# A change to a kernel

A Trainium2 kernel in Tile. Each change is traced through the code before it is run; then its result is given, and at the end why.

## The inputs

From the reference program:

~~~python
D_MODEL = 1024
BATCH = 1
SEQ = 1024
DEPTH = 1
HEAD_DIM = 64
MIX_WIDTH = D_MODEL
ATTN_WIDTH = MIX_WIDTH // 2
FOURIER_WIDTH = MIX_WIDTH - ATTN_WIDTH
N_FOURIER_GROUPS = FOURIER_WIDTH // HEAD_DIM
N_Q_HEADS = ATTN_WIDTH // HEAD_DIM
Q_PER_KV = 4
N_KV_HEADS = N_Q_HEADS // Q_PER_KV
KV_WIDTH = N_KV_HEADS * HEAD_DIM
IN_PROJ_WIDTH = FOURIER_WIDTH + ATTN_WIDTH + 2 * KV_WIDTH
WINDOW = 128
BLOCK = 128
N_BUCKETS = 32
MAX_DISTANCE = 128
N_EXPERTS = 16
CAPACITY_FACTOR = 2
D_EXPERT = 1024
N_ADA = 6
EPS = 1e-6
kernel_name = "hybrid_fourier_window_gqa_ec_moe_block"
_drawn_inputs = setup_inputs
def setup_inputs(seed: int = 0) -> dict:
    key = jax.random.key(seed)
    ks = jax.random.split(key, 18)
    f32 = jnp.float32
    nrm = lambda k, shape, s: jax.random.normal(k, shape, f32) * s
    L, D = DEPTH, D_MODEL
    return {
        "x": nrm(ks[0], (BATCH, SEQ, D), 1.0),
        "c": nrm(ks[1], (BATCH, D), 1.0),
        "rel_bias": nrm(ks[2], (N_BUCKETS, N_Q_HEADS), 0.5),
        "w_ada": nrm(ks[3], (L, D, N_ADA * D), 0.5 * D ** -0.5),
        "b_ada": nrm(ks[4], (L, N_ADA * D), 0.02),
        "norm_mix_g": 1.0 + nrm(ks[5], (L, D), 0.02),
        "norm_ffn_g": 1.0 + nrm(ks[6], (L, D), 0.02),
        "w_in": nrm(ks[7], (L, D, IN_PROJ_WIDTH), D ** -0.5),
        "w_fourier": nrm(ks[8], (L, N_FOURIER_GROUPS, HEAD_DIM, HEAD_DIM), HEAD_DIM ** -0.5),
        "b_fourier": nrm(ks[9], (L, N_FOURIER_GROUPS, HEAD_DIM), 0.02),
        "q_norm_g": 1.0 + nrm(ks[10], (L, HEAD_DIM), 0.02),
        "k_norm_g": 1.0 + nrm(ks[11], (L, HEAD_DIM), 0.02),
        "sink": nrm(ks[12], (L, N_Q_HEADS), 1.0),
        "w_out": nrm(ks[13], (L, MIX_WIDTH, D), MIX_WIDTH ** -0.5),
        "w_router": nrm(ks[14], (L, D, N_EXPERTS), D ** -0.5),
        "w_gate": nrm(ks[15], (L, N_EXPERTS, D, D_EXPERT), D ** -0.5),
        "w_up": nrm(ks[16], (L, N_EXPERTS, D, D_EXPERT), D ** -0.5),
        "w_down": nrm(ks[17], (L, N_EXPERTS, D_EXPERT, D), D_EXPERT ** -0.5),
    }
def setup_inputs(seed=0):
    import zlib
    import numpy as np
    out = dict(_drawn_inputs(seed))
    spreads = {}
    factors = {'rel_bias': 4.848,
     'b_ada': 3.583,
     'norm_mix_g': 8.0,
     'norm_ffn_g': 8.0,
     'b_fourier': 8.0,
     'q_norm_g': 8.0,
     'k_norm_g': 8.0,
     'sink': 8.0}
    for name, (base, spread) in spreads.items():
        noise = np.random.default_rng([zlib.crc32(name.encode()), seed]).standard_normal(out[name].shape)
        drawn = base * np.exp(spread * noise) if base else spread * noise
        out[name] = __import__('jax').numpy.asarray(drawn.astype(out[name].dtype))
    for name, factor in factors.items():
        out[name] = (out[name] * factor).astype(out[name].dtype)
    return out
~~~

## The kernel

This version passes the check below. Parts that the changes do not touch are left out, as marked.

~~~python
import itertools
import math
from contextlib import ExitStack
import numpy as np
import concourse.bass as bass
import concourse.tile as tile
from concourse import mybir
from concourse._compat import with_exitstack
F32 = mybir.dt.float32
F32R = mybir.dt.float32r
BF = mybir.dt.bfloat16
I32 = mybir.dt.int32
AF = mybir.ActivationFunctionType
OP = mybir.AluOpType
AX = mybir.AxisListType
D = 1024
S = 1024
NT = 8
KC = 8
HD = 64
NH = 8
NE = 16
CAP = 128
EPS = 1e-6
NEG = -1.0e30
NOSYNC = mybir.DependencyInfo(mybir.DependencyClass.NoSync, mybir.DependencyReason.DATA)
PINNED = ("PE", "DVE", "Activation", "Pool", "SP")
RAW1, RAW2, RAW3 = 4, 5, 4
SCRATCH = 4096
WLO = (0, 768, 768, 1280, 768, 1280, 768, 768)
VR, SB, PB, WB, YB = 3, 9, 2, 4, 3
OLD = NT - 2
NSW, RATE0, RATE1, RATE2 = 5, 3.0, 2.0, 1.3
TK = 3
EARLY, LATER, HELD = (0, 1, 2, 3, 9, 10), (13, 14, 4, 5, 6, 7, 8), 11
@with_exitstack
def block_kernel(ctx: ExitStack, tc: tile.TileContext, t_in, out):
    nc = tc.nc
    PE, ACT, DVE, POOL, SP = nc.tensor, nc.scalar, nc.vector, nc.gpsimd, nc.sync
    x = t_in["x"][0]
    w_ada, b_ada = t_in["w_ada"][0], t_in["b_ada"]
    w_in, w_out = t_in["w_in"][0], t_in["w_out"][0]
    w_gate, w_up, w_down = t_in["w_gate"][0], t_in["w_up"][0], t_in["w_down"][0]
    out2 = out[0]
    def pool(name, bufs=1, space=None, **kw):
        if space is None:
            return tc.tile_pool(name=name, bufs=bufs, reuse_waits="tile", **kw)
        return tc.tile_pool(name=name, bufs=bufs, space=space, **kw)
    cst = ctx.enter_context(pool("cst"))
    dram = ctx.enter_context(pool("dram", space=bass.MemoryType.DRAM))
    ps = ctx.enter_context(pool("ps", bufs=2, space=bass.MemoryType.PSUM))
    raw1 = ctx.enter_context(pool("raw1", bufs=RAW1))
    def pt(name="pt"):
        return ps.tile([128, 512], F32, name=name, tag="pt", bufs=2)
    def banks(stack, name, **tags):
        p = stack.enter_context(pool(name, space=bass.MemoryType.PSUM))
        return [lambda t=t, n=n: p.tile([128, 512], F32, name=t, tag=t, bufs=n) for t, n in tags.items()]
    def mm3(o, lh, ll, rh, rl, start, stop):
        PE.matmul(o, lh, rh, start=start, stop=False)
        PE.matmul(o, ll, rh, start=False, stop=False)
        return PE.matmul(o, lh, rl, start=False, stop=stop)
    def split(hi, lo, src, eng=None):
        ACT.activation(hi, src, AF.Copy)
        return (eng or DVE).tensor_tensor(lo, src, hi.bitcast(F32), op=OP.subtract)
    def raw(shape):
        return raw1.tile(shape, F32, name="raw", tag="raw")
    ident = cst.tile([128, 128], F32, name="ident")
    c_t = cst.tile([128, 8], F32, name="c_t")
    c_act = cst.tile([128, 8], F32, name="c_act")
    cols = cst.tile([128, 4, 8], F32, name="cols")
    bshc, bscc, ng1c, bfc = (cols[:, i, :] for i in range(4))
    ones = cst.tile([128, 256], F32, name="ones")
    mhalf = cst.tile([128, 16], F32, name="mhalf")
    G1c = cst.tile([128, 8], F32, name="G1c")
    sh1c = cst.tile([128, 8], F32, name="sh1c")
    aff = cst.tile([128, NT, NE], F32, name="aff")
    bestw = cst.tile([128, 32], F32, name="best")
    best = bestw[:, :NE]
    bestT = cst.tile([16, 128], F32, name="bestT")
    SP.dma_start(c_t, t_in["c"].rearrange("b (p j) -> (b p) j", j=8))
    ACT.activation(c_act, c_t, AF.Silu)
    POOL.memset(ones, 1.0)
    POOL.memset(mhalf, -0.5)
    md = dram.tile([4, D], F32, name="md")
    ydf = dram.tile([NT, 128, 4, 128], F32, name="ydf")
    yda = [dram.tile([128, 4, 128], F32, name=f"yda{t}") for t in range(NT)]
    h2d = dram.tile([S, D], F32, name="h2d")
    def mac(acc, u, n, j0):
        for j in range(n):
            w = c_act[:, j0 + j:j0 + j + 1]
            if j0 + j == 0:
                DVE.tensor_scalar(acc, u[:, j, :], w, None, op0=OP.mult)
            else:
                DVE.scalar_tensor_tensor(acc, u[:, j, :], w, acc, op0=OP.mult, op1=OP.add)
    def traced():
        return len(nc.cur_bb.bb.instructions)
    def in_order(start, *engines):
        last = {}
        for i in list(nc.cur_bb.bb.instructions)[start:]:
            e = str(i.engine).split(".")[-1]
            if e in engines:
                if e in last:
                    tc.add_manual_dep(i, last[e].name, NOSYNC, reason="program order")
                last[e] = i
    def drain(g):
        for _ in g:
            pass
    def ada_row(acc, br, px, part, cc):
        col = part * 1024 + cc * 512
        for jh in range(2):
            u = raw([128, 4, 512])
            SP.dma_start(u, w_ada_v[:, jh * 4:jh * 4 + 4, col:col + 512])
            for j in (0, 2):
                mac(acc, u[:, j:j + 2], 2, jh * 4 + j)
                yield
        SP.dma_start(br, b_ada[:, col:col + 512])
        yield
        p = px()
        PE.matmul(p[0:1], ones[:, 0:1], acc, start=True, stop=True)
        DVE.tensor_tensor(br, p[0:1], br, op=OP.add)
        SP.dma_start(md[part - 2:part - 1, cc * 512:cc * 512 + 512], br)
    w_ada_v = w_ada.rearrange("(p j) c -> p j c", j=8)
    w_in_v = w_in.rearrange("(k p) c -> p k c", p=128)
    def rms(pool_, src, name, tag, bufs, eng=None):
        junk = pool_.tile([128, D], BF, name="junk", tag=tag, bufs=bufs)
        ss = pool_.tile([128, 1], F32, name=name + "s", bufs=3)
        ACT.activation(junk, src, AF.Square, accum_out=ss)
        (eng or DVE).tensor_scalar(ss, ss, 1.0 / D, EPS, op0=OP.mult, op1=OP.add)
        rs = pool_.tile([128, 1], F32, name=name + "r", bufs=3)
        POOL.tensor_tensor(rs, ss, mhalf[:, 0:1], op=OP.pow)
        return rs
    p_at, p_u, p_a, p_w, p_f, p_b, p_c = (ExitStack() for _ in range(7))
    at = p_at.enter_context(pool("at", side="right"))
    at0 = p_at.enter_context(pool("at0", side="right"))
    ust = p_u.enter_context(pool("ust", side="right"))
    pu, pv, px = banks(p_a, "psA", pu=4, pv=1, px=1)
    p1 = p_a.enter_context(pool("p1"))
    qn = [at0.tile([128, 512], F32, name=f"qn{t}") for t in range(2)]
    gg = at0.tile([128, 64], F32, name="gg")
    khi = at.tile([128, 2, S], F32R, name="khi")
    klo = at.tile([128, 2, S], F32R, name="klo")
    vf = at.tile([128, NT, 128], F32, name="vf")
    qn += [at.tile([128, 512], F32, name=f"qn{t}") for t in range(2, NT)]
    u_n = [ust.tile([128, 512], F32, name=f"un{t}") for t in range(4)]
    u_hi = ust.tile([128, 4, 512], F32, name="u_hi")
    u_n += [u_hi[:, t, :] for t in range(4)]
    xs = {}
    def stage():
        return p1.tile([128, 1280], F32, name="ws", bufs=2)
    def load_x(t):
        xs[t] = p1.tile([128, D], F32, name="xt", bufs=4)
        SP.dma_start(xs[t], x[t * 128:(t + 1) * 128, :])
    def norm_x(t):
        rs = rms(p1, xs[t], "x", tag="hf", bufs=2)
        ACT.activation(xs[t], xs[t], AF.Copy, scale=rs)
    halves = [((0,), 0, 8), ((1,), 0, 8)] + [((k, k + 1), j, 4) for k in (2, 4, 6) for j in (0, 4)]
    def load_mod(h):
        ks, j, n = halves[h]
        w = len(ks) * 128
        u = raw([128, n, 2, w])
        for i, part in enumerate((1, 0)):
            c0 = part * 1024 + ks[0] * 128
            SP.dma_start(u[:, :, i, :], w_ada_v[:, j:j + n, c0:c0 + w])
        mods[h] = u.rearrange("p j a c -> p j (a c)")
    def mod_mac(h):
        ks, j, n = halves[h]
        if j == 0:
            maccs[ks] = qn[4 + (0, 1, 2, 0, 3, 0, 0)[ks[0]]][:, :len(ks) * 256]
        mac(maccs[ks], mods.pop(h), n, j)
    def mod_sum(*ks):
        acc = maccs.pop(ks)
        mp = pt()
        for i in range(2 * len(ks)):
            PE.matmul(mp[:, 2 * i:2 * i + 2], acc[:, i * 128:i * 128 + 128], ones[:, 0:2], start=True, stop=True)
        msums[ks] = mp
    def mod_cols(*ks):
        mp = msums.pop(ks)
        n = len(ks)
        c = slice(ks[0], ks[0] + n)
        DVE.tensor_tensor(G1c[:, c], mp[:, 0:2 * n:2], bscc[:, c], op=OP.add)
        DVE.tensor_tensor(G1c[:, c], G1c[:, c], ng1c[:, c], op=OP.mult)
        DVE.tensor_tensor(sh1c[:, c], mp[:, 2 * n:4 * n:2], bshc[:, c], op=OP.add)
    def chunk(ts, kc0, nk):
        tp = pt()
        w = len(ts) * 128
        n = nk * w
        for a in range(nk):
            for s_, t in enumerate(ts):
                PE.transpose(tp[:, a * w + s_ * 128:a * w + s_ * 128 + 128],
                             xs[t][:, (kc0 + a) * 128:(kc0 + a + 1) * 128], ident)
        hf = p1.tile([128, 512], F32, name="hf", bufs=2)
        hi = p1.tile([128, 512], F32R, name="hh", bufs=3)
        lo = p1.tile([128, 512], F32R, name="hl", bufs=3)
        for a in range(nk):
            kc = kc0 + a
            ACT.activation(hf[:, a * w:a * w + w], tp[:, a * w:a * w + w], AF.Identity, scale=G1c[:, kc:kc + 1],
                           bias=sh1c[:, kc:kc + 1])
        split(hi[:, :n], lo[:, :n], hf[:, :n], POOL)
        return hi, lo
    px_ = [px]
    def qknorm(t, kk):
        q_n = qn[t]
        ACT.activation(sq[:, 512:], kk, AF.Square)
        ACT.activation(sq[:, :512], q_n, AF.Square)
        qs = ust.tile([128, 10], F32, name="qs", bufs=2)
        DVE.tensor_reduce(qs, sq.rearrange("p (h d) -> p h d", d=64), axis=AX.X, op=OP.add)
        DVE.tensor_scalar(qs, qs, 1.0 / HD, EPS, op0=OP.mult, op1=OP.add)
        qr = ust.tile([128, 10], F32, name="qr", bufs=2)
        POOL.tensor_tensor(qr, qs, mhalf[:, :10], op=OP.pow)
        yield
        yield
        qv = q_n.rearrange("p (h d) -> p h d", d=64)
        POOL.tensor_tensor(qv, qv, qr[:, :8, None].to_broadcast([128, 8, 64]), op=OP.mult)
        kv_ = kk.rearrange("p (h d) -> p h d", d=64)
        POOL.tensor_tensor(kv_, kv_, qr[:, 8:10, None].to_broadcast([128, 2, 64]), op=OP.mult)
        kd = ust.tile([128, 2, 2, 64], F32, name="kd", bufs=2)
        for dup in range(2):
            POOL.tensor_tensor(kd[:, :, dup, :], kv_, gg[:, None, :].to_broadcast([128, 2, 64]), op=OP.mult)
        yield
        yield
        yield
        yield
        p = px_[0]()
        for kv in range(2):
            PE.transpose(p[:, kv * 128:kv * 128 + 128], kd[:, kv].rearrange("p a d -> p (a d)"), ident)
        split(khi[:, :, t * 128:t * 128 + 128], klo[:, :, t * 128:t * 128 + 128],
              p[:, :256].rearrange("p (a b) -> p a b", b=128))
    def load_w(kc):
        r = u_hi.rearrange("p a b -> p (a b)")[:, :1280] if kc % 3 == 2 else stage()
        SP.dma_start(r, w_in_v[:, kc, :])
        return r
    def low_w(kc, r):
        c = WLO[kc]
        for eng, c0, c1 in ((POOL, 0, c), (DVE, c, 1280)):
            if c0 < c1:
                eng.tensor_tensor(w_l[kc][:, c0:c1], r[:, c0:c1], w_h[kc][:, c0:c1].bitcast(F32), op=OP.subtract)
    t0 = traced()
    mods, maccs, msums = {}, {}, {}
    load_mod(0)
    load_x(0)
    load_x(1)
    rows = p1.tile([32, 128], F32, name="rows")
    SP.dma_start(ident, t_in["k_ident"])
    SP.dma_start(rows[0:16], b_ada[:, 0:2048].rearrange("l (j p) -> (l j) p", p=128))
    SP.dma_start(rows[16:24], t_in["norm_mix_g"].rearrange("l (j p) -> (l j) p", p=128))
    SP.dma_start(rows[24:28], t_in["b_fourier"].rearrange("l (j a) d -> (l j) (a d)", a=2))
    wraw = {0: load_w(0)}
    load_mod(1)
    wraw[1] = load_w(1)
    load_mod(2)
    rb = p1.tile([32, 8], F32, name="rb")
    qg, kg = (p1.tile([128, 64], F32, name=n_) for n_ in ("qg", "kg"))
    w_h, w_l = [None] * 8, [None] * 8
    pw = p_w.enter_context(pool("pw"))
    for k in range(8):
        w_h[k], w_l[k] = ((pw if k < 4 else p1).tile([128, 1280], F32R, name=f"w{x}{k}") for x in "hl")
    rs0 = rms(p1, xs[0], "x", tag="hf", bufs=2, eng=POOL)
    rs1 = rms(p1, xs[1], "x", tag="hf", bufs=2, eng=POOL)
    mod_mac(0)
    load_mod(3)
    wraw[2] = load_w(2)
    mod_sum(0)
    p = pt()
    PE.transpose(p[:, :28], rows[:28], ident[:28, :28])
    DVE.tensor_copy(cols.rearrange("p a b -> p (a b)")[:, :28], p[:, :28])
    DVE.tensor_scalar(bscc, bscc, 1.0, None, op0=OP.add)
    for t, r in enumerate((rs0, rs1)):
        DVE.tensor_scalar(xs[t], xs[t], r, None, op0=OP.mult)
    mod_cols(0)
    bg, ada, dfts = [], [], []
    def bg_tick():
        for g in bg:
            next(g, None)
        if ada:
            next(ada[0], None)
    def ada_all():
        for part in (2, 4, 3, 5):
            for cc in range(2):
                yield from ada_row(racc, br[0:1], px, part, cc)
        dfts.append(raw([128, 4, 512]))
        r = raw([128, 768])
        dfts.extend([r[:, 0:512].rearrange("p (j c) -> p j c", j=2), r[:, None, 512:640], r[:, None, 640:768]])
        for i, r in enumerate(dfts):
            SP.dma_start(r, t_in[f"k_dft{i}"].rearrange("(j p) c -> p j c", p=128))
    def project(ts, kc, hs_, o):
        for l, r in ((0, w_h), (1, w_h), (0, w_l)):
            for s_ in range(len(ts)):
                lhs = hs_[l][:, o + s_ * 128:o + s_ * 128 + 128]
                for acc, c0, c1 in zip(accs[s_], (0, 512, 1024), (512, 1024, 1280)):
                    PE.matmul(acc[:, :c1 - c0], lhs, r[kc][:, c0:c1], start=(kc == 0 and l == 0 and r is w_h),
                              stop=(kc == 7 and r is w_l))
    def finish(s_, t):
        au, aq, ak = accs[s_]
        kk = ust.tile([128, 128], F32, name="kk", bufs=2)
        ACT.activation(u_n[t], au, AF.Copy)
        DVE.tensor_copy(qn[t], aq)
        ACT.activation(kk, ak[:, :128], AF.Copy)
        ACT.activation(vf[:, t, :], ak[:, 128:256], AF.Copy)
        bg.append(qknorm(t, kk))
    pair = (0, 1)
    accs = [[pu(), pu(), (pv, px)[s_]()] for s_ in pair]
    def take(k):
        r = wraw.pop(k)
        ACT.activation(w_h[k], r, AF.Copy)
        if WLO[k] == 1280:
            low_w(k, r)
            h = chunk(pair, k, 1)
        else:
            h = chunk(pair, k, 1)
            low_w(k, r)
        if k + 3 < 8:
            wraw[k + 3] = load_w(k + 3)
        hs[k] = h
    def column(h):
        mod_mac(h)
        if h + 3 < 8:
            load_mod(h + 3)
    def scales(*ks):
        mod_sum(*ks)
        mod_cols(*ks)
    hs = {}
    take(0)
    column(1)
    project(pair, 0, hs.pop(0), 0)
    column(2)
    scales(1)
    take(1)
    column(3)
    project(pair, 1, hs.pop(1), 0)
    scales(2, 3)
    take(2)
    column(4)
    take(3)
    column(5)
    project(pair, 2, hs.pop(2), 0)
    scales(4, 5)
    take(4)
    load_x(2)
    column(6)
    project(pair, 3, hs.pop(3), 0)
    take(5)
    column(7)
    load_x(3)
    project(pair, 4, hs.pop(4), 0)
    project(pair, 5, hs.pop(5), 0)
    scales(6, 7)
    take(6)
    norm_x(2)
    take(7)
    project(pair, 6, hs.pop(6), 0)
    nxt = chunk((2,), 0, 4)
    project(pair, 7, hs.pop(7), 0)
    in_order(t0, *PINNED)
    ws = [stage(), stage()]
    sq, racc = ws[0][:, :640], ws[0][:, 640:1152]
    br = ws[1][:, :512]
    for s_ in pair:
        finish(s_, s_)
    SP.dma_start(rb, t_in["rel_bias"])
    oh, brow = racc[0:32], br[0:8]
    SP.dma_start(oh, t_in["k_bucket"])
    SP.dma_start(brow, t_in["k_band"].to_broadcast([8, 512]))
# ... lines 363 to 365 left out
    bd = dram.tile([8, 512], F32, name="bd")
    bd2 = dram.tile([128, 8, 512], F32, name="bd2")
    pfs, dh, dl, folded = [], [], [], []
    def hilo(slot, r, eng=None):
        h = pfs[0].tile([128, 512], F32R, name=f"f{slot}h")
        l = pfs[0].tile([128, 512], F32R, name=f"f{slot}l")
        split(h, l, r, eng)
        return h, l
    def fold(slot, a, b, add=POOL, sub=DVE, low=DVE):
        r = pfs[0].tile([128, 512], F32, name="fd", tag="fd", bufs=2)
        sub.tensor_tensor(r, a, b, op=OP.subtract)
        add.tensor_tensor(a, a, b, op=OP.add)
        return hilo(slot, r, low)
    def basis(p, i, n, wid):
        dh.append(p.tile([128, n, wid], F32R, name=f"dh{i}"))
        dl.append(p.tile([128, n, wid], F32R, name=f"dl{i}"))
    def level0(j):
        split(dh[0][:, j], dl[0][:, j], dfts[0][:, j])
        folded.append(fold(j, u_n[j], u_n[j + 4]))
    seq = [(t, kc) for t in range(2, NT) for kc in (0, 4)]
# ... lines 386 to 426 left out
    bias = pb.tile([128, 8, 384], F32, name="bias")
    SP.dma_start(bias, bass.AP(tensor=bd2.tensor, offset=bd2.offset + 127,
                               ap=[[8 * 512 - 1, 128], [512, 8], [1, 384]]))
    sink = pb.tile([128, NH], F32, name="sink")
    SP.dma_start(sink, t_in["sink"].to_broadcast([128, NH]))
    vring = [(pb.tile([128, 320], F32R, name=f"vh{i}"), pb.tile([128, 320], F32R, name=f"vl{i}")) for i in range(VR)]
    vs = [vring[t % VR] for t in range(NT)]
    pj, lgb, ypb = banks(p_b, "psB", pj=2, lg=3, yp=1)
    def vprep(t):
        h, l = vs[t]
        hv, lv = (o[:, 64:320].rearrange("p (a b) -> p a b", b=128)[:, :, 0:64] for o in (h, l))
        split(hv, lv, vf[:, t, :].rearrange("p (a b) -> p a b", b=64))
    st = {}
    def fourier():
        cs = pf.tile([128, 2, 128], F32, name="cs")
        SP.dma_start(cs, t_in["k_cs"].rearrange("a p c -> p a c"))
        wf = pf.tile([128, 4, 128], F32, name="wf")
        Af = pf.tile([128, 4, 128], F32, name="Af")
# ... lines 445 to 448 left out
        zero2 = pf.tile([128, 2], F32, name="zero2")
        POOL.memset(zero2, 0.0)
        p512 = pf.tile([128, 4, 2], F32, name="p512")
# ... lines 452 to 468 left out
        ABh = pf.tile([128, 2, 4, 128], F32R, name="ABh")
        ABl = pf.tile([128, 2, 4, 128], F32R, name="ABl")
# ... lines 471 to 478 left out
        ph, pl = ([pf.tile([128, 2, 256], F32R, name=f"p2{x}{i}") for i in range(2)] for x in "hl")
        for o in ph + pl:
            DVE.tensor_copy(o[:, 1, 192:194], zero2)
        p1h = pfs[0].tile([128, 4, 512], F32R, name="p1h", tag="dh0")
        p1l = pfs[0].tile([128, 4, 512], F32R, name="p1l", tag="dl0")
        def lower(cc):
            b = lgb()
            for lev, off, wid, n in ((1, 0, 256, 2), (2, 256, 128, 1), (3, 384, 128, 1)):
                for j in range(n):
                    h, l = st[lev, j]
                    mm3(b[:, off:off + wid], h[:, cc * 128:cc * 128 + 128], l[:, cc * 128:cc * 128 + 128],
                        dh[lev][:, j, :], dl[lev][:, j, :], j == 0, j == n - 1)
            return b
        def spread(cc, b):
            h, l = ph[cc % 2], pl[cc % 2]
            ACT.activation(p512[:, cc, :], b[:, 448:449].to_broadcast([128, 2]), AF.Copy)
            for off, dst, wid in ((0, 0, 128), (256, 128, 64)):
                v = b[:, off:off + 2 * wid].rearrange("p (a b) -> p a b", a=2)
                split(h[:, :, dst:dst + wid], l[:, :, dst:dst + wid], v)
            split(h[:, 0, 192:256], l[:, 0, 192:256], b[:, 384:448])
            split(h[:, 1, 193:256], l[:, 1, 193:256], b[:, 449:512])
        def chan(cc):
            h, l = ph[cc % 2], pl[cc % 2]
            q = [pj(), pj()]
            for i in range(2):
                for off, hh, ll in ((0, p1h[:, cc, i * 256:i * 256 + 256], p1l[:, cc, i * 256:i * 256 + 256]),
                                    (256, h[:, i], l[:, i])):
                    mm3(q[i][:, off:off + 256], ABh[:, i, cc], ABl[:, i, cc], hh, ll, True, True)
            return q
        def combine(cc, qa, qb):
            ya = pfs[0].tile([128, 512], F32, name="ya", tag="fd", bufs=2)
# ... lines 510 to 522 left out
        for cc in (2, 3, 0, 1):
            split(p1h[:, cc], p1l[:, cc], b1[cc])
        spread(0, lower(0))
        nxt = lower(1)
        yield
        for cc in range(4):
# ... lines 529 to 536 left out
    def span(t):
        return [b for b in (t - 1, t, t + 1) if 0 <= b < NT]
    def qprep(t, kv):
        pq = pt()
        for hp in range(2):
            PE.transpose(pq[:, hp * 128:hp * 128 + 128], qn[t][:, (kv * 2 + hp) * 128:(kv * 2 + hp + 1) * 128], ident)
        qk = pb.tile([128, 2, 2, 128], F32R, name="qk", bufs=2)
        pqv = pq[:, :256].rearrange("p (a b) -> p a b", b=128)
        for par in range(2):
            hi_r = slice(par * 64, par * 64 + 64)
            lo_r = slice(64 - par * 64, 128 - par * 64)
            ACT.activation(qk[hi_r, :, par, :], pqv[hi_r], AF.Copy)
            DVE.tensor_tensor(qk[lo_r, :, par, :], pqv[hi_r], qk[hi_r, :, par, :].bitcast(F32), op=OP.subtract)
        qks[t, kv] = qk
    def front(t, kv):
# ... lines 552 to 554 left out
        j0 = k0 - (t - 1) * 128
        qk = qks.pop((t, kv))
        m = pb.tile([128, 4], F32, name="m", bufs=4)
        negm = pb.tile([128, 4], F32, name="negm", bufs=4)
        den = pb.tile([128, 4], F32, name="den", bufs=4)
        es = pb.tile([128, 4], F32, name="es", bufs=4)
        rin = pb.tile([128, 4], F32, name="rin", bufs=4)
        sk = sink[:, kv * 4:kv * 4 + 4]
        sbs = []
        for i in range(4):
# ... lines 565 to 567 left out
            sb = pb.tile([128, 384], F32, name="sb", bufs=SB)
# ... lines 569 to 574 left out
        DVE.tensor_tensor(es, sk, m, op=OP.subtract)
# ... lines 576 to 580 left out
        DVE.tensor_tensor(den, den, es, op=OP.add)
# ... lines 582 to 588 left out
    def back(t, kv):
# ... lines 590 to 592 left out
        def flip_p(bi):
            pp = pt()
            for s_, i in enumerate((0, 2, 1, 3)):
                PE.transpose(pp[:, s_ * 128:s_ * 128 + 128], sbs[i][:, bi * 128:bi * 128 + 128], ident)
            ph_ = pb.tile([128, 512], F32R, name="pth", bufs=PB)
            pl_ = pb.tile([128, 512], F32R, name="ptl", bufs=PB)
            split(ph_, pl_, pp)
            return ph_, pl_
        nxt = flip_p(0)
# ... lines 602 to 613 left out
        if po is None:
            ya = pb.tile([128, 2, 128], F32, name="ya", bufs=2)
# ... lines 616 to 624 left out
    def ysplit(t, kv):
        ylive[0] += 1
        h = p3.tile([128, 2, 128], F32R, name="yah", bufs=YB)
        l = p3.tile([128, 2, 128], F32R, name="yal", bufs=YB)
        return h, l
    def load_x2(t):
        xh = raw([128, 2, D])
        SP.dma_start(xh[:, 0], x[t * 128:(t + 1) * 128, :])
        yt = at0.tile([128, 4, 128], F32, name="yt", tag="qn0")
        SP.dma_start(yt, ydf[t])
        yh = p3.tile([128, 4, 128], F32R, name="yh", bufs=2)
        yl = p3.tile([128, 4, 128], F32R, name="yl", bufs=2)
        split(yh, yl, yt)
        xts[t] = xh, yh, yl
    lastx = []
    def oproj(t):
# ... lines 641 to 645 left out
        lhs = [(yh[:, k, :], yl[:, k, :]) for k in range(4)]
        for kv in range(2):
            hl_ = ydone[t, kv]
            if hl_ is None:
                ya = at0.tile([128, 2, 128], F32, name="yb", tag="qn1")
# ... lines 651 to 655 left out
        ss = p3.tile([128, 2], F32, name="ss", bufs=2)
        for hf in range(2):
# ... lines 658 to 671 left out
            junk = at0.tile([128, 512], BF, name="junk", tag="qn1")
# ... lines 673 to 678 left out
        rs = p3.tile([128, 1], F32, name="rs", bufs=2)
        POOL.tensor_tensor(rs, ss[:, 0:1], mhalf[:, 0:1], op=OP.pow)
        x2s[t] = x2, rs
        def normed(c, prev):
            with tc.issue_after(prev.ins):
                DVE.scalar_tensor_tensor(h2[:, c], x2[:, c], rs, G2_r[:, c], op0=OP.mult, op1=OP.mult)
            POOL.tensor_tensor(h2[:, c], h2[:, c], sh2_r[:, c], op=OP.add)
# ... lines 686 to 697 left out
    def x2_flip(t, b, x2):
        if b == 0:
            x2Ts[t] = p3.tile([128, 8, 128], F32, name="x2T", bufs=1)
        p = pt()
        for k in range(4):
            PE.transpose(p[:, k * 128:k * 128 + 128], x2[:, (4 * b + k) * 128:(4 * b + k + 1) * 128], ident)
        ACT.activation(x2Ts[t][:, 4 * b:4 * b + 4].rearrange("p a b -> p (a b)"), p, AF.Copy)
    def tail(t, b0=0):
# ... lines 706 to 711 left out
        for kc in range(8):
            PE.matmul(p[:, :16], x2T[:, kc, :], wrG[:, kc, :], start=(kc == 0), stop=(kc == 7))
        lg = p3.tile([128, 16], F32, name="lg", bufs=2)
        DVE.scalar_tensor_tensor(lg, p[:, :16], rs, cb, op0=OP.mult, op1=OP.add)
        mx = p3.tile([128, 1], F32, name="mx", bufs=2)
        DVE.tensor_reduce(mx, lg, axis=AX.X, op=OP.max, negate=True)
        sm = p3.tile([128, 1], F32, name="sm", bufs=2)
        ex = p3.tile([128, 16], F32, name="ex", bufs=2)
        ACT.activation(ex, lg, AF.Exp, bias=mx, accum_out=sm)
        rsm = p3.tile([128, 1], F32, name="rsm", bufs=2)
# ... lines 722 to 725 left out
    def router_prep():
        n2 = p3.tile([64, 128], F32, name="sb_", bufs=1)[:24]
# ... lines 728 to 732 left out
        c2 = p3.tile([128, 24], F32, name="c2")
# ... lines 734 to 736 left out
        for kc in range(8):
            PE.matmul(p[0:1, :16], c2[:, kc:kc + 1], wr[:, kc, :], start=(kc == 0), stop=(kc == 7))
        row = p3.tile([1, 16], F32, name="row")
# ... lines 740 to 744 left out
    def bitonic(cur, n, stages, last=False):
        for st_ in stages:
            if last and st_ == 1:
                nx = sp[0].tile([32, 128], F32, name="R", bufs=2)[:n]
            else:
                nx = sp[0].tile([64, 128], F32, name="sc", bufs=2)[:n]
# ... lines 751 to 757 left out
    def sort_tiles(t, k):
# ... lines 759 to 762 left out
        a = sp[0].tile([128, 64], F32, name="sa", bufs=1)
# ... lines 764 to 767 left out
        for hf in range(2):
            DVE.tensor_copy(a[hf * w:hf * w + n], p[:n, hf * 64:hf * 64 + 64])
        m = w + n
        s_ = sp[0].tile([128, 64], F32, name="ss_", bufs=1)
# ... lines 772 to 776 left out
        b = sp[0].tile([64, 128], F32, name="sb_", bufs=1)
        DVE.tensor_copy(b[:n, :64], s_[w:m, ::-1])
        c = sp[0].tile([64, 128], F32, name="sc", bufs=2)[:n]
# ... lines 780 to 783 left out
    def top(x_, y_, n):
        r = sp[0].tile([64, 128], F32, name="sc", bufs=2)[:n]
        DVE.tensor_tensor(r, x_, y_[:, ::-1], op=OP.max)
        return (yield from bitonic(r, n, (64, 32, 16, 8, 4, 2, 1), True))
    def halve(R):
        h = sp[0].tile([64, 128], F32, name="sb_", bufs=1)[:32]
        DVE.stream_shuffle(h, R, [(i + 16) % 32 for i in range(32)])
        return (yield from top(R, h, 32))
    def sorter():
        c = yield from sort_tiles(0, 4)
        b = sp[0].tile([64, 128], F32, name="sb_", bufs=1)
        DVE.tensor_copy(b[:32], c[32:64])
        R = yield from top(c[:32], b[:32], 32)
        c = yield from sort_tiles(4, 2)
        R = yield from top(R, c, 32)
        R = yield from halve(R)
        for b in range(4):
            DVE.transpose(bestw[32 * b:32 * b + 32, :], R[:, 32 * b:32 * b + 32])
        DVE.tensor_copy(bestT, R[:16])
# ... lines 803 to 814 left out
        DVE.scalar_tensor_tensor(G2_r, G2_r, 1.0, ng2, op0=OP.add, op1=OP.mult)
        yield from filler2()
    def filler2():
        rate[0] = RATE2
        for t in range(NT):
            for _ in oproj(t):
                for _ in range(2 if t > 4 else 1):
                    next(srt, None)
                yield
    debt, rate = [0.0], [RATE1]
    def tick():
        debt[0] += rate[0]
        while debt[0] >= 1.0:
            debt[0] -= 1.0
            next(fill[0], None)
    ydone, x2s, x2Ts, xts, ylive = {}, {}, {}, {}, [0]
    after = {}
# ... lines 832 to 835 left out
    wo_h, wo_l = ([po0.tile([128, 2, D], F32R, name=f"wo{x}0")] for x in "hl")
    wo_v = w_out.rearrange("(k p) c -> p k c", p=128)
    wo_raw = []
    def wo_load():
        k = len(wo_raw)
        wo_raw.append(raw([128, 2, D]))
        SP.dma_start(wo_raw[k], wo_v[:, 2 * k:2 * k + 2, :])
# ... lines 843 to 853 left out
    for n in range(len(units) + 2):
# ... lines 855 to 857 left out
        if n == NSW:
# ... lines 859 to 868 left out
            g1_r, sh2_r, G2_r = (p3.tile([128, D], F32, name=n_) for n_ in ("g1_r", "sh2_r", "G2_r"))
            wr, wrG = (p3.tile([128, 8, NE], F32, name=n_) for n_ in ("wr", "wrG"))
            cb = p3.tile([128, NE], F32, name="cb")
            for i, r in enumerate((g1_r, sh2_r, G2_r)):
                SP.dma_start(r, md[i:i + 1, :].to_broadcast([128, D]))
            for k in range(1, 4):
                wo_h.append(po.tile([128, 2, D], F32R, name=f"woh{k}"))
                wo_l.append(po.tile([128, 2, D], F32R, name=f"wol{k}"))
# ... lines 877 to 909 left out
    NR = RAW1 + RAW2 + RAW3
    raws, cut = {}, []
    def load(m=None):
# ... lines 913 to 918 left out
        r = rp.tile([128, 2, D], F32, name="raw", tag="raw")
# ... lines 920 to 929 left out
    def cut_unit(eng=None, parts=1):
# ... lines 931 to 935 left out
        h = wp.tile([128, 2, D], F32R, name="wh", bufs=2)
        l = wp.tile([128, 2, D], F32R, name="wl", bufs=2)
# ... lines 938 to 948 left out
    g2_r = wk.tile([128, D], F32, name="g2_r")
    tri = rt.tile([128, 128], BF, name="tri")
    r1 = rt.tile([128, NT, NE], F32, name="r1")
# ... lines 952 to 954 left out
    tri_f = rt.tile([128, 3, 128], F32, name="tri_f")
    SP.dma_start(tri_f, t_in["k_tri"][1:4].rearrange("a p c -> p a c"))
    slots, both = tri_f[:, 0, :], tri_f[:, 1:3, :].rearrange("p a c -> p (a c)")
    below = tri_f[:, 2, :]
    ones_b = rt.tile([128, 128], BF, name="ones_b")
    POOL.memset(ones_b, 1.0)
    tok = rt.tile([128, NT, 2], F32, name="tok")
    SP.dma_start(tok, t_in["k_tok"])
    rank0 = tok[:, 0, 1:2]
    rank1 = rt.tile([128, 1], F32, name="rank1")
    DVE.tensor_scalar(rank1, rank0, 1.0, None, op0=OP.add)
    aux = rt.tile([128, NT, NE, 6], BF, name="aux")
    DVE.tensor_copy(aux[:, :, :, 0:2], tok[:, :, None, :].to_broadcast([128, NT, NE, 2]))
    POOL.memset(aux[:, :, :, 5], 0.0)
    def gate_parts(a, b):
        DVE.tensor_copy(aux[:, a:b, :, 2], aff[:, a:b])
        DVE.tensor_tensor(r1[:, a:b], aff[:, a:b], aux[:, a:b, :, 2], op=OP.subtract)
        DVE.tensor_copy(aux[:, a:b, :, 3], r1[:, a:b])
        DVE.tensor_tensor(r1[:, a:b], r1[:, a:b], aux[:, a:b, :, 3], op=OP.subtract)
        DVE.tensor_copy(aux[:, a:b, :, 4], r1[:, a:b])
    pos = rt.tile([128, NT, NE], F32, name="pos")
    sp[0] = rt
    def counted(gq, es):
        m = gq.shape[1]
        n = gq.shape[2]
        p = pa()
        PE.matmul(p[:, :m * n], tri, gq.rearrange("p a e -> p (a e)"), start=True, stop=False)
        for a in range(m - 1):
            PE.matmul(p[:, (a + 1) * n:m * n].rearrange("p (a e) -> p a e", e=n), ones_b,
                      gq[:, a:a + 1, :].to_broadcast([128, m - 1 - a, n]), start=False, stop=(a == m - 2))
        c = rt.tile([128, m, n], F32, name=f"cn{n}")
        DVE.scalar_tensor_tensor(c.rearrange("p a e -> p (a e)"), p[:, :m * n], 1.0, gq.rearrange("p a e -> p (a e)"),
                                 op0=OP.add, op1=OP.mult)
        return c
    def at_least(th, nt, es):
        n = es.stop - es.start
        gq = rt.tile([128, 2 * nt, n], BF, name=f"gq{n}")
        th = th[:, None, :].to_broadcast([128, nt, n])
        DVE.tensor_tensor(gq[:, :nt], aff[:, :nt, es], th, op=OP.is_gt)
        DVE.tensor_tensor(gq[:, nt:], aff[:, :nt, es], th, op=OP.is_equal)
        return gq
    def choose(e):
# ... lines 997 to 1000 left out
        acc = rt.tile([128, 5], F32, name="acc")
        v6, v7 = aff[:, OLD, e:e + 1], aff[:, OLD + 1, e:e + 1]
        def above(a, val):
            junk = rt.tile([128, 256], BF, name="junk", bufs=2)
            return DVE.scalar_tensor_tensor(junk, p[:, :256], val, ones, op0=OP.is_gt, op1=OP.mult, accum_out=acc[:, a:a + 1])
        above(0, best[:, e:e + 1])
        kept = rt.tile([128, 1], BF, name="kept")
# ... lines 1008 to 1013 left out
        edge = rt.tile([128, 1], F32, name="edge")
        e0 = DVE.scalar_tensor_tensor(edge, pn[:, :1], rank1, best[:, e:e + 1], op0=OP.is_equal, op1=OP.mult)
        with tc.issue_after(e0.ins):
            above(3, v7)
            for a, val, w, wid in ((2, v6, below, 128), (4, v7, both, 256)):
                junk = rt.tile([128, 256], BF, name="junk", bufs=2)
# ... lines 1020 to 1028 left out
        DVE.tensor_tensor(a, a, b, op=OP.add)
# ... lines 1030 to 1034 left out
    def thresholds():
# ... lines 1036 to 1038 left out
        R = yield from halve(c)
        R = yield from top(R[:16], bestT, 16)
        yield
        yield
        dg = rt.tile([16, 16], F32, name="dg")
# ... lines 1044 to 1064 left out
    def ahead(la):
        while len(cut) <= step[0] + la and len(cut) < len(units_):
            m = len(cut)
            if 6 <= m < 24 and m % 2 == 0:
                cut_unit(POOL, 2)
            else:
                cut_unit(None, 2 if m == len(units_) - 1 else 1)
    def product(acc, xh, xl, la=3, halves=False):
        n = step[0]
        u = n % 4
        if n:
            drain(itertools.islice(rest, 3))
        ahead(la)
        step[0] += 1
        wh, wl = cut[n]
        for k, hf in ((0, 0), (1, 0), (0, 1), (1, 1)) if halves else ((0, 0), (0, 1), (1, 0), (1, 1)):
            kc = 2 * u + k
            cs_ = slice(hf * 512, hf * 512 + 512)
            mm3(acc[hf], xh[:, kc, :], xl[:, kc, :], wh[:, k, cs_], wl[:, k, cs_], kc == 0, kc == 7)
    def gather_a(e):
        shared = (2, 4, 0, 0)[e] if e < 4 else NT
        oneh = wk.tile([128, NT, 128], BF, name="oneh", bufs=1)
        for t in range(NT):
            (POOL if t < shared else DVE).tensor_scalar(oneh[:, t, :], slots, pos[:, t, e:e + 1], None, op0=OP.is_equal)
        return oneh
    def gather(e, oneh=None):
# ... lines 1091 to 1095 left out
        idx = wk.tile([128, 1], I32, name="idx", bufs=4)
        DVE.tensor_scalar(idx, p[:, 0:1], p[:, 1:2], None, op0=OP.add)
        ax = wk.tile([128, 6], F32, name="ax", bufs=2)
        DVE.tensor_copy(ax, p[:, :6])
        gt = wk.tile([128, 2], F32, name="gt", bufs=4)
        DVE.tensor_tensor(gt[:, 0:1], ax[:, 3:4], ax[:, 4:5], op=OP.add)
        after["v"] = DVE.tensor_tensor(gt[:, 1:2], gt[:, 0:1], ax[:, 2:3], op=OP.add)
        xe = wk.tile([128, D], F32, name="xe", bufs=1)
# ... lines 1104 to 1106 left out
    def flip(src, e):
        h = wk.tile([128, 8, 128], F32R, name=f"t{e % 2}h", bufs=1)
        l = wk.tile([128, 8, 128], F32R, name=f"t{e % 2}l", bufs=1)
        for b in range(2):
            p = pt()
            for k in range(4):
                PE.transpose(p[:, k * 128:k * 128 + 128], src[:, (4 * b + k) * 128:(4 * b + k + 1) * 128], ident)
            split(h[:, 4 * b:4 * b + 4], l[:, 4 * b:4 * b + 4], p.rearrange("p (a b) -> p a b", b=128))
        return h, l
    def put(e, hT):
# ... lines 1117 to 1121 left out
        ys = wk.tile([128, D], F32, name="ys", bufs=1)
        for hf in range(2):
# ... lines 1124 to 1129 left out
        POOL.indirect_dma_start(out=out2, out_offset=bass.IndirectOffsetOnAxis(ap=idx[:, :1], axis=0),
                                in_=ys, in_offset=None, compute_op=OP.add)
# ... lines 1132 to 1137 left out
    c1 = choose(1)
# ... lines 1139 to 1166 left out
    for e in range(NE):
# ... lines 1168 to 1176 left out
        hs = wk.tile([128, D], F32, name="hs", bufs=1)
        for hf in range(2):
# ... lines 1179 to 1186 left out
        for hf in range(2):
# ... lines 1188 to 1195 left out
def _bucket(rel):
    n = np.abs(rel)
    nf = np.maximum(n, 1).astype(np.float32)
    large = 8 + (np.log(nf / np.float32(8)) / np.float32(math.log(16.0)) * np.float32(8)).astype(np.int32)
    large = np.minimum(large, 15)
    return np.where(rel > 0, 16, 0) + np.where(n < 8, n, large)
def constants():
    k = {"k_ident": np.eye(128, dtype=np.float32)}
    s = np.arange(1024, dtype=np.float64)
    def dft(rows, ks):
        ang = (s[:rows, None] * np.asarray(ks)[None, :]) % 1024 * (2 * np.pi / 1024)
        return np.concatenate([np.cos(ang), np.sin(ang)], axis=1)
# ... lines 1208 to 1234 left out
_INS = ["x", "c", "rel_bias", "w_ada", "b_ada", "norm_mix_g", "norm_ffn_g", "w_in", "w_fourier", "b_fourier",
        "q_norm_g", "k_norm_g", "sink", "w_out", "w_router", "w_gate", "w_up", "w_down"]
def kernel(**inputs):
# ... lines 1238 to 1241 left out
    for name, a in [(n, inputs[n]) for n in _INS] + list(constants().items()):
        a = np.ascontiguousarray(a)
        arrays[f"in_{name}_dram"] = a
        t_in[name] = nc.dram_tensor(f"in_{name}_dram", a.shape, mybir.dt.from_np(a.dtype), kind="ExternalInput").ap()
    out = nc.dram_tensor("out_0_dram", (1, S, D), F32, kind="ExternalOutput").ap()
# ... lines 1247 to 1251 left out
~~~

## The check

Each version is built for the chip and then run in the instruction-level simulator with its race detector on. The run must end, and the outputs must be finite and agree with the reference within bounds. A version can fail by a data race, a semaphore race, a deadlock, NaN or inf, wrong values, a read of memory that it has not written, or a refusal by the build. The simulator fills memory that was never written with NaN and refuses most reads of bytes that still belong to an earlier tile. Tile gives a tile its slot at its first write; tiles of one tag take their slots in the order in which the code first writes them, while other ready work may be reordered; a deadlock over slots is found when the kernel is built.

## Change 1, to the kernel above

~~~diff
--- before.py
+++ after.py
@@ -27,7 +27,6 @@
 PINNED = ("PE", "DVE", "Activation", "Pool", "SP")
 RAW1, RAW2, RAW3 = 4, 5, 4
 SCRATCH = 4096
-WLO = (0, 768, 768, 1280, 768, 1280, 768, 768)
 VR, SB, PB, WB, YB = 3, 9, 2, 4, 3
 OLD = NT - 2
 NSW, RATE0, RATE1, RATE2 = 5, 3.0, 2.0, 1.3
@@ -66,7 +65,7 @@
         return raw1.tile(shape, F32, name="raw", tag="raw")
     ident = cst.tile([128, 128], F32, name="ident")
     c_t = cst.tile([128, 8], F32, name="c_t")
-    c_act = cst.tile([128, 8], F32, name="c_act")
+    c_act = cst.tile([128, 8, 32], F32, name="c_act")
     cols = cst.tile([128, 4, 8], F32, name="cols")
     bshc, bscc, ng1c, bfc = (cols[:, i, :] for i in range(4))
     ones = cst.tile([128, 256], F32, name="ones")
@@ -78,20 +77,16 @@
     best = bestw[:, :NE]
     bestT = cst.tile([16, 128], F32, name="bestT")
     SP.dma_start(c_t, t_in["c"].rearrange("b (p j) -> (b p) j", j=8))
-    ACT.activation(c_act, c_t, AF.Silu)
+    POOL.memset(c_act, 0.0)
+    ACT.activation(c_act[:, :, 0], c_t, AF.Silu)
     POOL.memset(ones, 1.0)
     POOL.memset(mhalf, -0.5)
     md = dram.tile([4, D], F32, name="md")
     ydf = dram.tile([NT, 128, 4, 128], F32, name="ydf")
     yda = [dram.tile([128, 4, 128], F32, name=f"yda{t}") for t in range(NT)]
     h2d = dram.tile([S, D], F32, name="h2d")
-    def mac(acc, u, n, j0):
-        for j in range(n):
-            w = c_act[:, j0 + j:j0 + j + 1]
-            if j0 + j == 0:
-                DVE.tensor_scalar(acc, u[:, j, :], w, None, op0=OP.mult)
-            else:
-                DVE.scalar_tensor_tensor(acc, u[:, j, :], w, acc, op0=OP.mult, op1=OP.add)
+    def part_row(p, g, j, u, start, stop):
+        PE.matmul(p[32 * g:32 * g + 32, :u.shape[-1]], c_act[:, j, :], u, start=start, stop=stop)
     def traced():
         return len(nc.cur_bb.bb.instructions)
     def in_order(start, *engines):
@@ -105,20 +100,30 @@
     def drain(g):
         for _ in g:
             pass
-    def ada_row(acc, br, px, part, cc):
-        col = part * 1024 + cc * 512
-        for jh in range(2):
-            u = raw([128, 4, 512])
-            SP.dma_start(u, w_ada_v[:, jh * 4:jh * 4 + 4, col:col + 512])
-            for j in (0, 2):
-                mac(acc, u[:, j:j + 2], 2, jh * 4 + j)
-                yield
-        SP.dma_start(br, b_ada[:, col:col + 512])
+    def ada_rows(br, bq, px, part):
+        c0 = part * 1024
+        us = {}
+        def fetch(j):
+            us[j] = raw([128, 2048])
+            SP.dma_start(us[j], w_ada_v[:, j, c0:c0 + 2048])
+        for g in range(4):
+            SP.dma_start(bq[32 * g:32 * g + 1], b_ada[:, c0 + 512 * g:c0 + 512 * g + 512])
+        fetch(0)
+        fetch(1)
         yield
         p = px()
-        PE.matmul(p[0:1], ones[:, 0:1], acc, start=True, stop=True)
-        DVE.tensor_tensor(br, p[0:1], br, op=OP.add)
-        SP.dma_start(md[part - 2:part - 1, cc * 512:cc * 512 + 512], br)
+        for j in range(8):
+            u = us.pop(j)
+            for g in range(4):
+                part_row(p, g, j, u[:, 512 * g:512 * g + 512], j == 0, j == 7)
+            if j + 2 < 8:
+                fetch(j + 2)
+            yield
+            yield
+        DVE.tensor_tensor(br, p, bq, op=OP.add)
+        for g in range(4):
+            SP.dma_start(md[part - 2 + g // 2:part - 1 + g // 2, (g % 2) * 512:(g % 2) * 512 + 512],
+                         br[32 * g:32 * g + 1])
     w_ada_v = w_ada.rearrange("(p j) c -> p j c", j=8)
     w_in_v = w_in.rearrange("(k p) c -> p k c", p=128)
     def rms(pool_, src, name, tag, bufs, eng=None):
@@ -163,16 +168,19 @@
             SP.dma_start(u[:, :, i, :], w_ada_v[:, j:j + n, c0:c0 + w])
         mods[h] = u.rearrange("p j a c -> p j (a c)")
     def mod_mac(h):
-        ks, j, n = halves[h]
-        if j == 0:
-            maccs[ks] = qn[4 + (0, 1, 2, 0, 3, 0, 0)[ks[0]]][:, :len(ks) * 256]
-        mac(maccs[ks], mods.pop(h), n, j)
+        ks, j0, n = halves[h]
+        w = len(ks) * 256
+        if j0 == 0:
+            msums[ks] = px()
+        u = mods.pop(h)
+        for j in range(n):
+            part_row(msums[ks], (j0 + j) % 4, j0 + j, u[:, j], j0 + j < 4, j0 + j >= 4)
     def mod_sum(*ks):
-        acc = maccs.pop(ks)
-        mp = pt()
+        mp = msums[ks]
+        acc = qn[4 + (0, 1, 2, 0, 3, 0, 0)[ks[0]]][:, :len(ks) * 256]
+        ACT.activation(acc, mp[:, :len(ks) * 256], AF.Copy)
         for i in range(2 * len(ks)):
             PE.matmul(mp[:, 2 * i:2 * i + 2], acc[:, i * 128:i * 128 + 128], ones[:, 0:2], start=True, stop=True)
-        msums[ks] = mp
     def mod_cols(*ks):
         mp = msums.pop(ks)
         n = len(ks)
@@ -195,7 +203,7 @@
             kc = kc0 + a
             ACT.activation(hf[:, a * w:a * w + w], tp[:, a * w:a * w + w], AF.Identity, scale=G1c[:, kc:kc + 1],
                            bias=sh1c[:, kc:kc + 1])
-        split(hi[:, :n], lo[:, :n], hf[:, :n], POOL)
+        split(hi[:, :n], lo[:, :n], hf[:, :n])
         return hi, lo
     px_ = [px]
     def qknorm(t, kk):
@@ -230,12 +238,9 @@
         SP.dma_start(r, w_in_v[:, kc, :])
         return r
     def low_w(kc, r):
-        c = WLO[kc]
-        for eng, c0, c1 in ((POOL, 0, c), (DVE, c, 1280)):
-            if c0 < c1:
-                eng.tensor_tensor(w_l[kc][:, c0:c1], r[:, c0:c1], w_h[kc][:, c0:c1].bitcast(F32), op=OP.subtract)
+        DVE.tensor_tensor(w_l[kc], r, w_h[kc].bitcast(F32), op=OP.subtract)
     t0 = traced()
-    mods, maccs, msums = {}, {}, {}
+    mods, msums = {}, {}
     load_mod(0)
     load_x(0)
     load_x(1)
@@ -274,9 +279,8 @@
         if ada:
             next(ada[0], None)
     def ada_all():
-        for part in (2, 4, 3, 5):
-            for cc in range(2):
-                yield from ada_row(racc, br[0:1], px, part, cc)
+        for part in (2, 4):
+            yield from ada_rows(br, racc, px, part)
         dfts.append(raw([128, 4, 512]))
         r = raw([128, 768])
         dfts.extend([r[:, 0:512].rearrange("p (j c) -> p j c", j=2), r[:, None, 512:640], r[:, None, 640:768]])
@@ -287,8 +291,9 @@
             for s_ in range(len(ts)):
                 lhs = hs_[l][:, o + s_ * 128:o + s_ * 128 + 128]
                 for acc, c0, c1 in zip(accs[s_], (0, 512, 1024), (512, 1024, 1280)):
-                    PE.matmul(acc[:, :c1 - c0], lhs, r[kc][:, c0:c1], start=(kc == 0 and l == 0 and r is w_h),
-                              stop=(kc == 7 and r is w_l))
+                    first = kc == 0 and l == 0 and r is w_h and not (s_ and c0 == 1024)
+                    PE.matmul(acc[:, :c1 - c0], lhs, r[kc][:, c0:c1], start=first, stop=(kc == 7 and r is w_l),
+                              skip_group_check=c0 == 1024)
     def finish(s_, t):
         au, aq, ak = accs[s_]
         kk = ust.tile([128, 128], F32, name="kk", bufs=2)
@@ -298,16 +303,13 @@
         ACT.activation(vf[:, t, :], ak[:, 128:256], AF.Copy)
         bg.append(qknorm(t, kk))
     pair = (0, 1)
-    accs = [[pu(), pu(), (pv, px)[s_]()] for s_ in pair]
+    both_kv = pv()
+    accs = [[pu(), pu(), both_kv[:, 256 * s_:256 * s_ + 256]] for s_ in pair]
     def take(k):
         r = wraw.pop(k)
         ACT.activation(w_h[k], r, AF.Copy)
-        if WLO[k] == 1280:
-            low_w(k, r)
-            h = chunk(pair, k, 1)
-        else:
-            h = chunk(pair, k, 1)
-            low_w(k, r)
+        h = chunk(pair, k, 1)
+        low_w(k, r)
         if k + 3 < 8:
             wraw[k + 3] = load_w(k + 3)
         hs[k] = h
~~~

### Trace

1. Hunks in order.
 - `WLO` is removed, and `low_w` becomes one DVE subtract over 1280 columns.
 - `c_act` grows from [128,8] to [128,8,32]: Pool zeroes it, ACT writes column 0 of each j.
 - `mac` gives way to `part_row`, PE matmuls into partitions 32g..32g+31 of a PSUM tile.
 - `ada_row` becomes `ada_rows(br, bq, px, part)`: [128,2048] raw tiles, four bias DMAs, one [128,512] add, four `md` stores.
 - `mod_mac` accumulates in a `px()` bank kept in `msums`; `mod_sum` copies that bank into `qn[4..7]`, then writes sums back to it. `maccs` goes.
 - `chunk`'s low half moves from Pool to DVE.
 - `ada_all` runs parts 2 and 4 with `br` and `racc`.
 - `project` gets a `first` flag and `skip_group_check`; the two k/v accumulators share the one `pv` bank, columns 0-255 and 256-511.
 - `take` uses one order.

2. `low_w`, `take`, `chunk`. `w_l[kc]` is [128,1280], as are `r` and `w_h[kc]`, written by `ACT.activation(w_h[k], r, AF.Copy)` before the subtract. `split` with no engine means DVE, with SBUF operands. No name `WLO` survives in a printed line. These close.

3. `c_act`. `POOL.memset(c_act, 0.0)` covers all 256 columns, then `ACT.activation(c_act[:, :, 0], c_t, AF.Silu)` writes 8 of them. Tile orders the write after the memset, and the matmuls after both. `c_act[:, j, :]` is a [128,32] stationary operand, M=32. Growth is 992 bytes per partition. Closed.

4. Is `part_row`'s output legal and does it accumulate? The output starts at partition 0, 32, 64 or 96, which the Trainium skill gives as the column-tile positions. In `mod_mac(0)`, j = 0..3 start quadrants 0..3 and j = 4..7 add to them. The skill's PSUM page measures a `first_mm` clear as bank × written quadrants, so starting quadrant 1 leaves quadrant 0's bits alone. For the split halves, j0=0 gives four starts and j0=4 four adds. All 128 rows are written, so the ACT copy in `mod_sum` reads nothing unwritten, and the ones matmul adds 4 real rows and 124 zeros. The arithmetic closes.

5. Can the shared `pv` bank lose a partial sum? At kc=0, l=0, r=w_h, s_=0 starts the third accumulator and clears the bank's bits; s_=1 has `first` false for c0 == 1024, finds clear bits and overwrites columns 256-511. Later passes add. PE matmuls complete in program order, so this closes.

6. How long does a `px` tile live? The pool line is `pu, pv, px = banks(p_a, "psA", pu=4, pv=1, px=1)`: one slot for tag px. Previously `px` served the second k/v accumulator during this phase and the modulation sums came from `pt()`. Now `both_kv` sits in `pv`, leaving `px` to modulation alone.
 First trip: `mod_mac(0)` takes px for (0,); `mod_sum(0)` copies it and writes it again; `mod_cols(0)` reads it last. All three are traced before the next `px()`, so the slot returns.

7. Second trip, in traced order: `take(0)`, `column(1)`, `project(pair, 0, ...)`, `column(2)`, `scales(1)`.
 - `column(1)` calls `mod_mac(1)`; `halves[1]` is ((1,), 0, 8), so `msums[(1,)] = px()`, and eight matmuls fill it. Call it X1.
 - `column(2)` calls `mod_mac(2)`; `halves[2]` is ((2,3), 0, 4), j0 is 0, so `msums[(2, 3)] = px()`, call it X2, first written by the `part_row` matmul at j=0.
 - `scales(1)` only now calls `mod_sum(1)`, which reads X1 with ACT and writes it with two PE matmuls, then `mod_cols(1)`, which reads X1 with DVE.
 X2's first write needs the single px slot. X1 gives it up only after all of its accessors, the two PE matmuls and DVE reads of `scales(1)` included.

8. Could the scheduler move `scales(1)` ahead of `mod_mac(2)`? `in_order(t0, *PINNED)` closes off that way out. `t0 = traced()` precedes `load_mod(0)`, and the call comes after `project(pair, 7, ...)`; PINNED includes "PE". Each PE instruction in the range gets a dependency on the previous traced one. So the matmuls of `mod_sum(1)` must follow those of `mod_mac(2)`. The X2 matmul waits for X1's release; the release waits for `mod_sum(1)`'s matmuls; those wait for the X2 matmul. That is a cycle with no free slot, on every schedule.

9. The remaining trips: `column(3)` adds to X2, then `scales(2, 3)` finishes it before `column(4)` opens (4,5); `scales(4, 5)` comes before `column(6)`. Those would fit one slot. Only the pair (1,) and (2,3) overlaps.

10. `ada_rows`. Parts 2 and 4 fetch columns 2048-4095 and 4096-6143; the `md` rows are 0,1 and 2,3, as before. The add `DVE.tensor_tensor(br, p, bq, op=OP.add)` reads all 128 rows of `racc`. The printed writers are four one-row bias DMAs (rows 0, 32, 64, 96) and the `oh` load of rows 0-31. Who writes rows 33-63, 65-95 and 97-127? `mac` used to write `racc` whole; it is gone, and `sq` covers other columns. Lines 363 to 365 are left out. On the printed lines this reads bytes of a `ws` slot that an earlier weight tile filled, a second fault, but only met at run time.

11. Weighing. The slot cycle over px is certain, because the order on PE is pinned, and a deadlock over slots shows when the kernel is built. The unwritten rows of `racc` could be met only once the program runs, so they rank second. Nothing found earlier looks like an illegal operand. The forecast is a deadlock at the first write of the (2,3) modulation tile in `column(2)`, waiting on the (1,) tile that `scales(1)` has yet to finish.

Verdict before the run: it deadlocks (chance of passing: 3 in 100).

### Result

The version deadlocked.

~~~text
DeadlockException: Deadlock detected!
Tile px_254 (needed by I-255, InstMatmult from kernel.py::89) is waiting for a slot of tag 'px' (without tag= or offset=, a tile's tag is its name) of pool 'psA' (bufs=1); all of that tag's slots are held by px_224.
Tile ws_279 (needed by I-280, InstDMACopy from kernel.py::238) is waiting for a slot of tag 'ws' (without tag= or offset=, a tile's tag is its name) of pool 'p1' (bufs=2); all of that tag's slots are held by ws_142, ws_222.
If the tiles on a line above must be live at the same time, raise bufs= for their tag or give some of them another tag.
  line 1249, in kernel: with tile.TileContext(nc) as tc:
~~~

## Trying a fix

Steps 7 and 8 found it: px_254 is the (2, 3) tile, px_224 the (1,) tile; ws_279 is stuck behind. scales(1) must precede column(2). Also cured: step 10's unwritten racc rows; also removed: the overlap in traced order on px between ada_rows, which keeps px across yields, and qknorm.

~~~diff
--- before.py
+++ after.py
@@ -121,6 +121,7 @@
             yield
             yield
-        DVE.tensor_tensor(br, p, bq, op=OP.add)
         for g in range(4):
+            row = slice(32 * g, 32 * g + 1)
+            DVE.tensor_tensor(br[row], p[row], bq[row], op=OP.add)
             SP.dma_start(md[part - 2 + g // 2:part - 1 + g // 2, (g % 2) * 512:(g % 2) * 512 + 512],
                          br[32 * g:32 * g + 1])
@@ -206,5 +207,5 @@
         split(hi[:, :n], lo[:, :n], hf[:, :n])
         return hi, lo
-    px_ = [px]
+    px_ = [pt]
     def qknorm(t, kk):
         q_n = qn[t]
@@ -325,6 +326,6 @@
     column(1)
     project(pair, 0, hs.pop(0), 0)
+    scales(1)
     column(2)
-    scales(1)
     take(1)
     column(3)
~~~

The (1,) tile is now summed and read before the (2, 3) tile is first written, so one px slot serves every trip. The four adds read only rows that the bias DMAs wrote, and qknorm takes a pt tile whose uses are traced together. The remaining risks are another px() in the left-out lines while ada_rows holds its bank, and the 992 bytes that c_act gains in each partition. Chance of passing: 72 in 100.

The patched version passed the check.

The build went through and the run passed, so the slot cycle is gone; the patched version was not run on a chip. The patch cures the fault, and gives up issuing `column(2)` ahead of the sums of (1,). The row-wise adds and `px_ = [pt]` were not tested alone; whether the px hazard in `qknorm` was real rests on left-out lines. `POOL.memset(racc, 0.0)` after `br` is set would be another way to cover the unwritten rows.

## Why change 1 failed

The deciding rule is the one slot of tag `px` in the pool line together with the PE order pinned by `in_order(t0, *PINNED)`: no access of the tile that holds the slot may wait, through data or a pinned order, for the next tile's first write. Here the two PE matmuls of `mod_sum(1)` write the (1,) tile and are pinned behind the first write of the (2, 3) tile. Before the change the accumulators lived in `qn` tiles and the sums in `pt()`, whose tag has two slots; the only px tile of this phase held the second k/v accumulator.

On a chip. The build stops while the instructions are being ordered, so no program exists and nothing reaches a chip.

The trace in hindsight. The forecast was right, for the right cause. Steps 6 to 8 decided it: one px slot, two overlapping tiles, PE order pinned.

Step 10 rested partly on left-out lines 363 to 365: the unwritten rows of `racc` were never met by a run. The patched version adds only the four rows that the bias DMAs write, so whether the failing version would have stopped there stays open. The ws wait went unforeseen. The failing build confirmed nothing about step 9's later trips; the patched version keeps their order and passed with one px slot.

To carry over. When an accumulator moves into a single-buffer tag, walk the calls in traced order and check that no read or write of the tile that holds the slot waits, through data or a manual order on an engine, for the next tile's first write. Tracing all of a tile's accesses before the next tile's first write is the simple way to avoid it.
